# A change to a kernel

A Trainium2 kernel in raw Bass. Each change is traced through the code before it is run; then its result is given, and at the end why.

## The inputs

From the reference program:

~~~python
D_MODEL = 1024
BATCH = 1
SEQ = 512
DEPTH = 2
DEC_BATCH = 8
DEC_SEQ = 8
PAST_LEN = 4096
PAGE_SIZE = 128
N_MIXERS = 2
N_HEADS = 4
DK = D_MODEL // 8
DV = D_MODEL // 4
QK_W = N_HEADS * DK
V_W = N_HEADS * DV
CONV_W = 4
GATE_RANK = 16
GLA_NORMALIZER = 16.0
D_FF = ((8 * D_MODEL // 3 + 255) // 256) * 256
MLSTM_CHUNK = 64
GLA_CHUNK = 32
N_MLSTM = (DEPTH + 1) // 2
N_GLA = DEPTH // 2
EPS = 1e-6
kernel_name = 'hybrid_mlstm_gla_macaron_step'
_drawn_inputs = setup_inputs
def setup_inputs(seed: int = 0) -> dict:
    key = jax.random.key(seed)
    ks = jax.random.split(key, 24)
    nrm = lambda k, shape, s: jax.random.normal(k, shape, jnp.float32) * s
    mlstm_in_w = 2 * QK_W + 2 * V_W + 2 * N_HEADS
    gla_in_w = 2 * QK_W + 2 * V_W + GATE_RANK
    f_bias = jnp.linspace(3.0, 6.0, N_HEADS, dtype=jnp.float32)[None, :] + nrm(ks[15], (N_MLSTM, N_HEADS), 0.01)
    return {
        'x_prompt': nrm(ks[0], (BATCH, SEQ, D_MODEL), 1.0),
        'x_sample': nrm(ks[1], (DEC_BATCH, DEC_SEQ, D_MODEL), 1.0),
        'state_mlstm_C': nrm(ks[2], (N_MLSTM, DEC_BATCH, N_HEADS, DK, DV), 0.5),
        'state_mlstm_n': nrm(ks[3], (N_MLSTM, DEC_BATCH, N_HEADS, DK), 0.5),
        'state_mlstm_m': nrm(ks[4], (N_MLSTM, DEC_BATCH, N_HEADS), 0.5),
        'state_mlstm_conv': nrm(ks[5], (N_MLSTM, DEC_BATCH, CONV_W - 1, 2 * QK_W), 1.0),
        'state_gla_S': nrm(ks[6], (N_GLA, DEC_BATCH, N_HEADS, DK, DV), 0.5),
        'norm_w': 1.0 + nrm(ks[7], (DEPTH, 3, D_MODEL), 0.02),
        'final_norm_w': 1.0 + nrm(ks[8], (D_MODEL,), 0.02),
        'ffn_w_gate': nrm(ks[9], (DEPTH, 2, D_MODEL, D_FF), D_MODEL ** -0.5),
        'ffn_w_up': nrm(ks[10], (DEPTH, 2, D_MODEL, D_FF), D_MODEL ** -0.5),
        'ffn_w_down': nrm(ks[11], (DEPTH, 2, D_FF, D_MODEL), D_FF ** -0.5),
        'mlstm_w_in': nrm(ks[12], (N_MLSTM, D_MODEL, mlstm_in_w), D_MODEL ** -0.5),
        'mlstm_conv_w': nrm(ks[13], (N_MLSTM, CONV_W, 2 * QK_W), CONV_W ** -0.5),
        'mlstm_conv_b': nrm(ks[14], (N_MLSTM, 2 * QK_W), 0.01),
        'mlstm_b_i': nrm(ks[16], (N_MLSTM, N_HEADS), 0.1),
        'mlstm_b_f': f_bias,
        'mlstm_hnorm_w': 1.0 + nrm(ks[17], (N_MLSTM, V_W), 0.02),
        'mlstm_w_out': nrm(ks[18], (N_MLSTM, V_W, D_MODEL), V_W ** -0.5),
        'gla_w_in': nrm(ks[19], (N_GLA, D_MODEL, gla_in_w), D_MODEL ** -0.5),
        'gla_w_a2': nrm(ks[20], (N_GLA, GATE_RANK, QK_W), GATE_RANK ** -0.5),
        'gla_b_a': nrm(ks[21], (N_GLA, QK_W), 0.01),
        'gla_hnorm_w': 1.0 + nrm(ks[22], (N_GLA, V_W), 0.02),
        'gla_w_out': nrm(ks[23], (N_GLA, V_W, D_MODEL), V_W ** -0.5),
    }
def setup_inputs(seed=0):
    import zlib
    import numpy as np
    out = dict(_drawn_inputs(seed))
    spreads = {}
    factors = {'final_norm_w': 2.995, 'mlstm_hnorm_w': 3.27, 'gla_b_a': 8.0, 'gla_hnorm_w': 6.328}
    for name, (base, spread) in spreads.items():
        noise = np.random.default_rng([zlib.crc32(name.encode()), seed]).standard_normal(out[name].shape)
        drawn = base * np.exp(spread * noise) if base else spread * noise
        out[name] = __import__('jax').numpy.asarray(drawn.astype(out[name].dtype))
    for name, factor in factors.items():
        out[name] = (out[name] * factor).astype(out[name].dtype)
    return out
~~~

## The kernel

This version passes the check below. Parts that the changes do not touch are left out, as marked.

~~~python
import concourse.bass as bass
from concourse import mybir
from contextlib import ExitStack
import numpy as np
D_MODEL = 1024
SEQ, DEC_BATCH, DEC_SEQ = 512, 8, 8
N_HEADS, DK, DV = 4, 128, 256
CONV_W = 4
GATE_RANK = 16
GLA_NORMALIZER = 16.0
D_FF = 2816
EPS = 1e-6
P = 128
SAMPLE = DEC_BATCH * DEC_SEQ
TOK = SAMPLE + SEQ
HALF_TOK = TOK // 2
# ... lines 17 to 20 left out
TILE_AT = [0] + [SAMPLE + P * c for c in range(N_CH)]
# ... lines 22 to 30 left out
def schedule():
    out, pair, hidden, seven = [], 0, 0, 0
    for layer in range(2):
        for part in ("a", "mixer", "b"):
            norm = 3 * layer + ("a", "mixer", "b").index(part)
            if part == "mixer":
                for kind, pairs in (("QK", 4), ("MIX", 8), ("OUT", 4)):
                    out.append(dict(kind=kind, pairs=pairs, base=pair, mixer=layer, norm=norm, k=KT_X))
                    pair += pairs
                continue
# ... lines 41 to 49 stand in the diff
    return out, pair
PHASES, N_PAIRS = schedule()
def constants():
    s, t = np.arange(P)[:, None], np.arange(P)[None, :]
    ident = np.eye(P, dtype=np.float32)
    ones = np.ones((P, P), np.float32)
    causal = np.where(s <= t, 0.0, NEG).astype(np.float32)
    same = (s // DEC_SEQ == t // DEC_SEQ) & (s <= t)
    causal_s = np.where(same, 0.0, NEG).astype(np.float32)[:, :SAMPLE]
# ... lines 59 to 74 left out
GATES = F_AT + N_HEADS
G_LOW = KT_X * GATES
# ... lines 77 to 88 left out
def program(nc, io):
# ... lines 90 to 92 left out
    with ctx:
        def sb(name, shape, dt=f32):
            return ctx.enter_context(nc.sbuf_tensor(name, shape, dt))
        def sem(name):
            return ctx.enter_context(nc.semaphore(name))
# ... lines 98 to 107 left out
        th_hi = inner.enter_context(nc.sbuf_tensor("th_hi", [P, 4, 4, HALF_TOK], f32r))
        inner.close()
        v_tok = sb("v_tok", [P, TT, N_HEADS * DV])
        scratch = sb("scratch", [P, 10, TOK])
# ... lines 112 to 139 left out
        th_lo = inner.enter_context(nc.sbuf_tensor("th_lo", [P, 4, 4, HALF_TOK], f32r))
# ... lines 141 to 156 left out
        def T(i):
            return scratch[:, i, :]
        def T2(i):
            return scratch[:, i:i + 2, :]
# ... lines 161 to 179 left out
        def conv_out_at(m):
            at = (m % 3) * (N_HEADS * TOK // 3)
            return og[:, N_HEADS:KT_X, :].rearrange("p a n -> p (a n)")[:, at:at + CONV_OUT]
# ... lines 183 to 190 left out
        def late_weights(tensor, pp, blk, n):
            at = (2 * (pp - 2) + blk) * n
            return tensor[:, :, :].rearrange("p k n -> p (k n)")[:, at:at + n]
        def unit(buf, half, u):
            return buf[:, 2 * half + u // 2, u % 2 * UNIT:(u % 2 + 1) * UNIT]
        def raw_tiles(half, blk, odd):
            return raw[:, 2 * half + blk, :].rearrange("p (k o n) -> p k o n", o=2, n=P)[:, :, odd, :]
# ... lines 198 to 202 left out
        FIRST, SECOND = slice(0, HALF_TOK), slice(HALF_TOK, TOK)
        P1_COPY, U2_COPY, U4_COPY = T(3)[:, FIRST], T(3)[:, SECOND], T(4)[:, FIRST]
# ... lines 205 to 207 left out
        norm_in, const_in, state_in, state_out, out_done = (sem(n) for n in (
            "norm_in", "const_in", "state_in", "state_out", "out_done"))
# ... lines 210 to 215 left out
        even_ready, u_sum, u_hi_done, u_lo_done, gate_ready, up_ready = (sem(n) for n in (
            "even_ready", "u_sum", "u_hi_done", "u_lo_done", "gate_ready", "up_ready"))
# ... lines 218 to 242 left out
        final_ready, dve_chain, act_chain = sem("final_ready"), sem("dve_chain"), sem("act_chain")
# ... lines 244 to 247 left out
        def _(sp):
            def block_source(ph, i, s):
                if ph["kind"] == "G":
                    w = io["w_gate"] if s % 2 == 0 else io["w_up"]
                    m = ph["ffn"] * (D_FF // P) + ph["k0"] + 2 * i + s // 2
                    return w[bass.ds(m, 1), :, :]
                if ph["kind"] == "D":
                    m = ph["ffn"] * KT_X + 4 * i + s
# ... lines 256 to 280 left out
            def mlstm_loads(base):
# ... lines 282 to 284 left out
                for row, src in enumerate((T(6), T(7), T(3))):
# ... lines 286 to 350 left out
            for j, ph in enumerate(PHASES):
# ... lines 352 to 366 left out
        def _(pe):
            def split_product(out, w_pair, x_pair, first, last):
                (wh, wl), (xh, xl) = w_pair, x_pair
                for j, (a, b) in enumerate(((wh, xh), (wh, xl), (wl, xh))):
                    for o, c in out:
                        ins = nc.tensor.matmul(o, a, b[:, c] if c is not None else b,
                                               start=first and j == 0, stop=last and j == 2)
                return ins
            def src_waits(ph):
                if ph["kind"] == "D":
                    return [(0, hl_ready, ph["hidden"] - 1), (ph["k"] - 1, hl_ready, ph["hidden"])]
# ... lines 378 to 406 left out
            def seven_pair(ph, i, half):
                m = 2 * i + half
                pair, w, b = ph["base"] + m, ph["seven"] + m, 4 * half
                even, odd = (lambda buf, k: buf[:, 2 * k, :]), (lambda buf, k: buf[:, 2 * k + 1, :])
                def product(u, bank, right, first):
                    for k in range(KT_X // 2):
                        ws = slice(k * P, (k + 1) * P)
                        wh, wl = unit(w_hi, half, u)[:, ws], unit(w_lo, half, u)[:, ws]
                        xh, xl = right(k)
                        for j, (left, b_) in enumerate(((wh, xh), (wh, xl), (wl, xh))):
                            ins = nc.tensor.matmul(ps[:, bank, FIRST], left, b_, start=first and k == 0 and j == 0,
                                                   stop=k == KT_X // 2 - 1 and j == 2, skip_group_check=True)
                    return ins
                def x_tiles(pick, c):
                    return lambda k: (half_of(pick(xn_hi, k), c), half_of(pick(xn_lo, k), c))
                def t_tiles(t):
                    return lambda k: (th_hi[:, t, k, :], th_lo[:, t, k, :])
                if ph["group"]:
                    pe.wait_ge(t_lo_done, 8 * (ph["ffn"] + 1))
                else:
                    pe.wait_ge(u_lo_done, 4 * (ph["ffn"] + 1))
                pe.wait_ge(unit_lo, 5 * w + 1)
                product(0, b + 1, x_tiles(even, 0), True).then_inc(product_done, 1)
                pe.wait_ge(lo_done, 2 * pair + 1)
                product(1, b, x_tiles(odd, 0), True).then_inc(product_done, 1)
                pe.wait_ge(unit_lo, 5 * w + 2)
                pe.wait_ge(copy_done, 3 * w + 1)
                product(2, b + 1, t_tiles(1), False).then_inc(product_done, 1)
                pe.wait_ge(unit_lo, 5 * w + 3)
                product(3, b + 2, t_tiles(2), True).then_inc(product_done, 1)
                pe.wait_ge(unit_lo, 5 * w + 4)
                pe.wait_ge(copy_done, 3 * w + 2)
                product(0, b + 1, t_tiles(0), False).then_inc(product_done, 1)
                pe.wait_ge(lo_done, 2 * pair + 2)
                product(1, b + 3, t_tiles(3), True).then_inc(product_done, 1)
                pe.wait_ge(unit_lo, 5 * w + 5)
                pe.wait_ge(copy_done, 3 * w + 3)
                return product(2, b + 1, x_tiles(odd, 1), False)
# ... lines 445 to 452 left out
            def phase(ph):
                consumer = ph["kind"] == "G" and ph["group"] == 0
                def iteration(i, first_norm=False, bank_wait=True, by_bank=(), seven=()):
                    for half in range(2):
                        pair = ph["base"] + 2 * i + half
                        if bank_wait:
                            pe.wait_ge(psum_free, pair - 1)
                        ins = seven_pair(ph, i, half) if half in seven else feature_pair(ph, i, half, half in by_bank)
                        if first_norm and half == 0:
                            ins = token_sums(ph["norm"])
                        ins.then_inc(pe_done, 1)
# ... lines 464 to 470 stand in the diff
                        iteration(i, seven=(0, 1) if ph["kind"] == "G" else ())
            def pairwise(bank, bank_s, left, right):
                for c in range(N_CH):
                    ts = slice(SAMPLE + c * P, SAMPLE + (c + 1) * P)
                    ins = nc.tensor.matmul(ps[:, bank, c * P:(c + 1) * P], left[:, ts], right[:, ts],
                                           start=True, stop=True)
                if bank_s is not None:
                    ins = nc.tensor.matmul(ps[:, bank_s, 0:P], left[:, 0:P], right[:, 0:P], start=True, stop=True)
# ... lines 479 to 499 left out
            def sample_pieces(mixer, h, bank):
                def at(i, n):
# ... lines 502 to 505 left out
                return at
            def early_gates(mixer, base):
                pe.wait_ge(psum_free, base)
                pe.wait_ge(gate_lo_done, 1)
                for k in range(KT_X):
                    at = k * GATES if mixer == 0 else G_LOW + k * GATE_RANK
                    gs = slice(at, at + P)
# ... lines 513 to 516 left out
            def mix_qk(ph):
                base, mixer = ph["base"], ph["mixer"]
                def decay_logits(h, bank):
                    for j, (a, b) in enumerate(PIECES):
# ... lines 521 to 550 left out
            def rstd_columns(ph):
# ... lines 552 to 554 left out
                for tt, at in enumerate(TILE_AT):
                    ins = nc.tensor.matmul(ps[:, 3, tt:tt + 1], rstd[0:1, at:at + P], ones[0:1, 0:1],
                                           start=True, stop=True)
                ins.then_inc(rt_done, 1)
            def o_part(ph, h, blk, kh, piece=None):
# ... lines 560 to 570 left out
                for k in range(4 * kh, 4 * kh + 4):
# ... lines 572 to 574 left out
                    if piece is not None:
                        piece(k % 4, 4)
            def v_tile(ph, h, tt, piece=None):
# ... lines 578 to 587 left out
                out, at = ps[:, tt // 2, (tt % 2) * 256:(tt % 2) * 256 + 256], TILE_AT[tt]
                for k in range(KT_X):
                    ws = slice(k * P, (k + 1) * P)
                    xs = slice(at, at + P)
                    for j, (a, b) in enumerate(((xn_hi, w_hi), (xn_lo, w_hi), (xn_hi, w_lo))):
# ... lines 593 to 599 left out
                    if piece is not None:
# ... lines 601 to 635 left out
            def mlstm_mix(ph):
                base = ph["base"]
                def gate_columns():
                    pe.wait_ge(rexp_done, 1)
                    pe.wait_ge(psum_free, base)
                    for tt, at in enumerate(TILE_AT):
                        n = P if tt else SAMPLE
                        for j, r in enumerate((4, 5)):
                            ins = nc.tensor.matmul(ps[0:n, 7, 8 * tt + 4 * j:8 * tt + 4 * j + 4],
                                                   T(r)[0:N_HEADS, at:at + n], ident[0:N_HEADS, 0:N_HEADS],
# ... lines 646 to 738 left out
            def first_out(ph, sums, tails):
# ... lines 740 to 745 left out
                sums()
# ... lines 747 to 752 left out
            def gla_mix(ph):
# ... lines 754 to 833 left out
                for h in range(2):
                    at = 1 if h == 0 else 2
                    o_part(ph, h + 1, 0, 0)
                    updates_of(h), level(h + 2, at)
                    o_part(ph, h + 1, 0, 1)
                    level(h + 2, at + 1)
                    o_part(ph, h + 1, 1, 0, sample_part(h, 4))
                    level(h + 2, at + 2)
                    o_part(ph, h + 1, 1, 1)
                    sample_updates_of(h, 0, 4), level(h + 2, at + 3)
                    v_tile(ph, h + 1, 0)
                    sample_updates_of(h, 1, 4), level(h + 2, at + 4)
                    v_tile(ph, h + 1, 1)
                    prompt_out(h), level(h + 2, at + 5)
# ... lines 848 to 887 left out
            def last_down(ph):
                base, n = ph["base"], ph["k"] * P
                def sums(c):
# ... lines 891 to 909 left out
                pe.wait_ge(hl_ready, ph["hidden"] - 1)
                piece(0, early)
                piece(1, early)
                pe.wait_ge(hl_ready, ph["hidden"])
                piece(0, last).then_inc(pe_done, 1)
                piece(1, last).then_inc(pe_done, 1)
                for j in range(2, 8):
                    pe.wait_ge(psum_free, base + j - 2)
                    piece(j, range(ph["k"])).then_inc(pe_done, 1)
                    if j == 4:
                        sums(0)
                sums(1)
# ... lines 922 to 934 left out
        def _(act):
            chain = [0]
            def own(ins):
                chain[0] += 1
                ins.then_inc(act_chain, 1)
                act.wait_ge(act_chain, chain[0])
            def split(ph, i, half, first=False):
# ... lines 942 to 944 left out
                for blk in range(2):
                    slot = 2 * half + blk
                    act.wait_ge(raw_full[slot], 8 * (pair - half) + 16)
                    nc.scalar.activation(w_hi[:, slot, :], raw[:, slot, :], ACT.Copy).then_inc(hi_done, 1)
            def split_next(j, i, half):
                ph = PHASES[j]
                if half == 0:
                    split(ph, i, 1, first=j == 0 and i is 0)
                elif isinstance(i, int) and 2 * i + 2 == ph["pairs"]:
                    if j + 1 < len(PHASES):
                        split(PHASES[j + 1], 0, 0)
                else:
                    split(ph, i + 1, 0)
            def unit_high(half, u, src):
                return nc.scalar.activation(by_tile(unit(w_hi, half, u)), src, ACT.Copy)
            def weights_high(ph, i, half):
                pair = ph["base"] + 2 * i + half
                act.wait_ge(pe_done, pair - 1)
                act.wait_ge(raw_full[2 * half], 8 * (pair - half) + 16)
                unit_high(half, 0, raw_tiles(half, 0, 0)).then_inc(unit_hi, 1)
                unit_high(half, 1, raw_tiles(half, 0, 1)).then_inc(hi_done, 1)
            def sums_high(ph, i, half):
                w = ph["seven"] + 2 * i + half
                act.wait_ge(sum_ready, 4 * w + 3)
                unit_high(half, 2, by_tile(S2)).then_inc(unit_hi, 1)
                unit_high(half, 3, by_tile(S3)).then_inc(unit_hi, 1)
            def product_copy(dst, half):
                return nc.scalar.activation(dst, ps[:, 4 * half + 1, FIRST], ACT.Copy).then_inc(copy_done, 1)
            def seven_start(ph, i, half):
                w = ph["seven"] + 2 * i + half
                act.wait_ge(product_done, 6 * w + 1)
                product_copy(P1_COPY, half)
                unit_high(half, 0, by_tile(S1)).then_inc(unit_hi, 1)
            def seven_rest(j, ph, i, half, last):
                pair, w = ph["base"] + 2 * i + half, ph["seven"] + 2 * i + half
# ... lines 980 to 985 left out
                if not last:
                    weights_high(ph, *step(i, half))
# ... lines 988 to 991 left out
                else:
                    sums_high(ph, *step(i, half))
            def seven_rows(ph, i, half, last):
                m = 2 * i + half
                w, pair, q = ph["seven"] + m, ph["base"] + m, ph["hidden"] + m
                if ph["group"]:
                    act.wait_ge(part_ready, 4 * w + 1)
                    nc.scalar.activation(T(0)[:, FIRST], T(0)[:, FIRST], ACT.Silu)
                    act.wait_ge(pe_done, pair + 1)
                    nc.scalar.activation(T(0)[:, SECOND], ps[:, 4 * half + 1, FIRST], ACT.Silu).then_inc(gate_done, 1)
                else:
                    act.wait_ge(gate_ready, ph["scaled"] + m + 1)
                    nc.scalar.activation(T(0), T(0), ACT.Silu).then_inc(gate_done, 1)
                if not last:
                    seven_start(ph, *step(i, half))
                act.wait_ge(psum_free, pair + 1)
                nc.scalar.activation(h_hi[:, bass.ds(m, 1), :].rearrange("p o t -> p (o t)"), T(2), ACT.Copy)\
                    .then_inc(hh_done, 1)
            def t_high(ph, pp):
                n = 8 * ph["ffn"] + 2 * pp
                act.wait_ge(t_ready, n + 1)
                nc.scalar.activation(xn_hi[:, 2 * pp:2 * pp + 2, :], T2(3), ACT.Copy).then_inc(t_hi_done, 1)
                act.wait_ge(t_ready, n + 2)
                nc.scalar.activation(th_hi[:, :, pp, :], T2(5).rearrange("p a (c n) -> p (a c) n", c=2), ACT.Copy)\
                    .then_inc(t_hi_done, 1)
            def xn_high(norm, m):
                nc.scalar.activation(xn_hi[:, m, :], x[:, m, :], ACT.Copy, scale=norm_w[:, norm, m:m + 1])\
                    .then_inc(xn_hi_done, 1)
            def squares(norm, pp):
                if pp >= 2:
                    act.wait_ge(ssq_done, 4 * norm + pp - 1)
                nc.scalar.activation(T2(5) if pp == 0 else T2(3), x[:, 2 * pp:2 * pp + 2, :], ACT.Square)\
# ... lines 1024 to 1027 left out
            def evac_g(ph, i, half, between=None):
                m = 2 * i + half
                q = ph["plain"] + m
                act.wait_ge(tg_ready, q + 1)
                nc.scalar.activation(T(0), T(0), ACT.Silu).then_inc(silu_done, 1)
                if between:
                    between()
                act.wait_ge(h_ready, q + 1)
                nc.scalar.activation(h_hi[:, bass.ds(m, 1), :].rearrange("p o t -> p (o t)"), T(2), ACT.Copy)\
                    .then_inc(hh_done, 1)
            def u_even(ph, pp):
                act.wait_ge(ssq_done, 4 * ph["norm"] + 3)
                if pp >= 2:
                    act.wait_ge(u_sum, 4 * ph["ffn"] + pp - 1)
                nc.scalar.activation(T(3 + pp % 2), x[:, 2 * pp, :], ACT.Copy,
# ... lines 1043 to 1049 stand in the diff
                def seven_half(i, half, last=False):
                    seven_rest(j, ph, i, half, last)
                    seven_rows(ph, i, half, last)
                if ph["group"]:
                    seven_start(ph, 0, 0)
                    with act.Fori(0, n - 1) as i:
                        seven_half(i, 0)
                        seven_half(i, 1)
                else:
                    split_next(j, 0, 0)
                    u_even(ph, 0)
                    u_even(ph, 1)
                    u_high(ph, 0)
# ... lines 1063 to 1081 stand in the diff
            def d_phase(j, ph):
                for pp in range(4):
                    if pp == 3 and not ph["last"]:
                        weights_high(PHASES[j + 1], 0, 0)
                        sums_high(PHASES[j + 1], 0, 0)
                    else:
                        split_next(j, pp // 2, pp % 2)
                    if ph["group"] == 0:
                        for n in ((0, 1), (2,), (3,), ())[pp]:
# ... lines 1091 to 1098 left out
            def gates_copy(mixer):
                act.wait_ge(gates_done, mixer + 1)
                n, dst = (GATES, T(8)) if mixer == 0 else (GATE_RANK, T(2))
                nc.scalar.activation(two(dst[0:n, :]), ps[0:n, 4:6, 0:HALF_TOK], ACT.Copy).then_inc(gates_copied, 1)
            def mlstm_conv(base):
                def first_tap(m):
# ... lines 1105 to 1114 left out
                    nc.scalar.activation(conv_out[:, w, 0, :], buf[:, CONV_OUT:CONV_ALL], ACT.Copy)
                    nc.scalar.activation(conv_out[:, w, 1:, :], conv_seq(buf)[:, :, DEC_SEQ:CONV_S], ACT.Copy)\
# ... lines 1117 to 1123 left out
            def mlstm_qk(j, ph):
# ... lines 1125 to 1133 left out
                own(nc.scalar.activation(T(5)[R], T(5)[R], ACT.Exp))
# ... lines 1135 to 1153 left out
            def take_stage(mixer, h, bank):
                u = N_HEADS * mixer + h
                act.wait_ge(stage_done, u + 1)
                nc.scalar.activation(staged(mixer), ps[:, bank, :].rearrange("p (i n) -> p i n", n=DV), ACT.Copy)\
                    .then_inc(stage_taken, 1)
            def sample_squares(mixer, h, bank):
                act.wait_ge(ht_s_ready, N_HEADS * mixer + h + 1)
                nc.scalar.activation(T2(5)[:, :, 0:SAMPLE], two(ps[:, bank, 0:2 * SAMPLE]), ACT.Square)\
                    .then_inc(hsq_s_done, 1)
            def prompt_squares(mixer, h):
                act.wait_ge(ht_ready, N_HEADS * mixer + h + 1)
                nc.scalar.activation(T2(5)[:, :, SAMPLE:TOK], ps[:, 4:6, :], ACT.Square).then_inc(hsq_done, 1)
            def high_values(mixer, h):
# ... lines 1167 to 1171 left out
                for r in (0, SAMPLE):
                    nc.scalar.activation(vs_hi[r:r + SAMPLE, :], v_tok[0:SAMPLE, 0, h * DV:(h + 1) * DV], ACT.Copy)\
                        .then_inc(vs_hi_done, 1)
            def root(mixer, h):
                act.wait_ge(hvar_ready, N_HEADS * mixer + h + 1)
                own(nc.scalar.activation(T(9), T(9), ACT.Ln))
                nc.scalar.activation(T(9), T(9), ACT.Exp, scale=-0.5).then_inc(hr_ready, 1)
            def high(mixer, h):
                act.wait_ge(y_ready, N_HEADS * mixer + h + 1)
                nc.scalar.activation(y_hi_of(h), T2(7), ACT.Copy).then_inc(y_hi, 1)
# ... lines 1182 to 1244 left out
            def decay_parts(heads):
                for h in heads:
# ... lines 1247 to 1250 left out
                    for j, (a, b) in enumerate(PIECES):
# ... lines 1252 to 1258 left out
                own(ins)
# ... lines 1260 to 1265 left out
            def gla_qk(j, ph):
                for pp in range(4):
                    split_next(j, pp // 2, pp % 2)
# ... lines 1269 to 1313 left out
            def mix_out(j, ph):
                norm = ph["norm"] + 1
                for pp in range(4):
                    if pp:
                        split_next(j, pp // 2, pp % 2)
# ... lines 1319 to 1322 left out
            def last_down(j, ph):
                base, n = ph["base"], ph["k"] * P
                def late_split(pp):
                    act.wait_ge(pe_done, base)
                    for blk in range(2):
                        slot = 2 * (pp % 2) + blk
                        act.wait_ge(raw_full[slot], 8 * (base + 2) + 16)
                        nc.scalar.activation(late_weights(xn_hi, pp, blk, n), raw[:, slot, 0:n], ACT.Copy)\
                            .then_inc(hi_done, 1)
                def half_squares(i):
# ... lines 1333 to 1336 left out
                    nc.scalar.activation(half_of(T2(5) if pp == 0 else T2(3), c), half_of(x[:, 2 * pp:2 * pp + 2, :], c),
# ... lines 1338 to 1352 left out
            nc.scalar.activation(rstd[SAMPLE:P, 0:1], vs_lo[SAMPLE:P, 0:1].bitcast(f32), ACT.Copy)
# ... lines 1354 to 1364 left out
            nc.scalar.activation(gate_hi[:, :], gate_raw, ACT.Copy).then_inc(gate_hi_done, 1)
            act_phases = {"G": g_phase, "D": d_phase, "OUT": mix_out}
            act_mixers = {"QK": (mlstm_qk, gla_qk), "MIX": (mlstm_mix, gla_mix)}
            for j, ph in enumerate(PHASES):
# ... lines 1369 to 1375 left out
        def _(pool):
            G = nc.gpsimd
            G.memset(vs_lo[SAMPLE:P, :].bitcast(f32), 0.0).then_inc(zero_done, 1)
            for u in range(2 * N_HEADS):
# ... lines 1380 to 1385 left out
                G.tensor_tensor(vs_lo[0:SAMPLE, :], v_tok[0:SAMPLE, 0, hs], vs_hi[0:SAMPLE, :].bitcast(f32), ALU.subtract)\
# ... lines 1387 to 1390 left out
                G.tensor_tensor(k_hl[SAMPLE:P, :], k_tok_s[:, :], k_hl[0:SAMPLE, :].bitcast(f32), ALU.subtract)\
# ... lines 1392 to 1402 left out
        def _(dve):
            V = nc.vector
            chain = [0]
            def own(ins):
                chain[0] += 1
                ins.then_inc(dve_chain, 1)
                dve.wait_ge(dve_chain, chain[0])
            def split(ph, i, half, blocks=range(2)):
                pair = ph["base"] + 2 * i + half
                for blk in blocks:
                    slot = 2 * half + blk
                    dve.wait_ge(hi_done, 2 * pair + blk + 1)
                    V.tensor_tensor(w_lo[:, slot, :], raw[:, slot, :], w_hi[:, slot, :].bitcast(f32),
                                    ALU.subtract).then_inc(lo_done, 1)
            def split_next(j, i, half):
                ph = PHASES[j]
                if half == 0:
                    split(ph, i, 1)
                elif isinstance(i, int) and 2 * i + 2 == ph["pairs"]:
                    if j + 1 < len(PHASES):
                        split(PHASES[j + 1], 0, 0)
                else:
                    split(ph, i + 1, 0)
            def unit_low(half, u, src):
                return V.tensor_tensor(by_tile(unit(w_lo, half, u)), src, by_tile(unit(w_hi, half, u)).bitcast(f32),
                                       ALU.subtract)
            def sum_3(ph, i, half):
# ... lines 1430 to 1432 left out
                V.tensor_tensor(by_tile(S3), raw_tiles(half, 0, 0), raw_tiles(half, 1, 0), ALU.subtract)\
                    .then_inc(sum_ready, 1)
            def sum_1(ph, i, half):
                w = ph["seven"] + 2 * i + half
# ... lines 1437 to 1440 left out
            def sum_2(ph, i, half):
                dve.wait_ge(sum_ready, 4 * (ph["seven"] + 2 * i + half) + 2)
                V.tensor_tensor(by_tile(S2), by_tile(S1), raw_tiles(half, 0, 0), ALU.subtract).then_inc(sum_ready, 1)
            def sum_4(ph, i, half):
                m = 2 * i + half
                dve.wait_ge(sum_ready, 4 * (ph["seven"] + m) + 3)
                V.tensor_tensor(by_tile(S4), raw_tiles(half, 0, 1), by_tile(S2), ALU.subtract).then_inc(sum_ready, 1)
                dve.wait_ge(hi_done, 2 * (ph["base"] + m) + 1)
                unit_low(half, 1, raw_tiles(half, 0, 1)).then_inc(lo_done, 1)
            def sums_low(ph, i, half):
                w = ph["seven"] + 2 * i + half
# ... lines 1452 to 1455 left out
            def part(dst, half, bank, copy):
                return V.tensor_tensor(dst, ps[:, 4 * half + bank, FIRST], copy, ALU.add).then_inc(part_ready, 1)
            def rows_scale(ph, i, half):
                m = 2 * i + half
                dve.wait_ge(part_ready, 4 * (ph["seven"] + m) + 4)
                V.tensor_tensor(T(0)[:, FIRST], T(0)[:, FIRST], rstd[:, FIRST], ALU.mult)
                dve.wait_ge(pe_done, ph["base"] + m + 1)
                V.tensor_tensor(T(0)[:, SECOND], ps[:, 4 * half + 1, FIRST], rstd[:, SECOND], ALU.mult)\
                    .then_inc(gate_ready, 1)
                V.tensor_tensor(T(1), T(1), rstd[:, :], ALU.mult).then_inc(up_ready, 1)
            def rows_product(ph, i, half):
                m = 2 * i + half
                w = ph["seven"] + m
                dve.wait_ge(gate_done, w + 1)
                if ph["group"]:
                    dve.wait_ge(part_ready, 4 * w + 4)
                else:
                    dve.wait_ge(up_ready, ph["scaled"] + m + 1)
                V.tensor_tensor(T(2), T(0), T(1), ALU.mult).then_inc(psum_free, 1)
            def rows_low(ph, i, half):
                m = 2 * i + half
                dve.wait_ge(psum_free, ph["base"] + m + 1)
                dve.wait_ge(hh_done, ph["hidden"] + m + 1)
                hh = h_hi[:, bass.ds(m, 1), :].rearrange("p o t -> p (o t)").bitcast(f32)
                V.tensor_tensor(h_lo[:, bass.ds(m, 1), :].rearrange("p o t -> p (o t)"), T(2), hh, ALU.subtract)\
                    .then_inc(hl_ready, 1)
            def seven_pair(j, ph, i, half, before, last):
                pair, w = ph["base"] + 2 * i + half, ph["seven"] + 2 * i + half
                after = step(i, half)
                if before and ph["group"] == 0:
                    rows_scale(ph, *before)
                if not last:
                    dve.wait_ge(unit_lo, 5 * w + 3)
                    sum_3(ph, *after)
                if before:
                    rows_product(ph, *before)
                dve.wait_ge(sum_ready, 4 * w + 4)
                dve.wait_ge(unit_hi, 5 * w + 4)
                unit_low(half, 0, by_tile(S1)).then_inc(unit_lo, 1)
                if before:
                    rows_low(ph, *before)
                dve.wait_ge(hi_done, 2 * pair + 2)
                unit_low(half, 1, raw_tiles(half, 1, 1)).then_inc(lo_done, 1)
                dve.wait_ge(copy_done, 3 * w + 1)
                dve.wait_ge(product_done, 6 * w + 2)
                part(T(0)[:, FIRST], half, 0, P1_COPY)
                dve.wait_ge(unit_hi, 5 * w + 5)
                unit_low(half, 2, by_tile(S4)).then_inc(unit_lo, 1)
                if not last:
                    dve.wait_ge(unit_lo, 5 * w + 4)
                    sum_1(ph, *after)
                    sum_2(ph, *after)
                dve.wait_ge(copy_done, 3 * w + 2)
                dve.wait_ge(product_done, 6 * w + 4)
                part(T(4)[:, SECOND], half, 2, U2_COPY)
                if not last:
                    dve.wait_ge(unit_lo, 5 * w + 5)
                    sum_4(ph, *after)
                dve.wait_ge(copy_done, 3 * w + 3)
                part(T(1)[:, SECOND], half, 2, U4_COPY)
                if last:
                    split(PHASES[j + 1], 0, 0, (0,))
                else:
                    sums_low(ph, *after)
                dve.wait_ge(product_done, 6 * w + 6)
                dve.wait_ge(part_ready, 4 * w + 2)
# ... lines 1522 to 1542 stand in the diff
                dve.wait_ge(u_sum, n + 1)
# ... lines 1544 to 1550 stand in the diff
                n = 8 * ph["ffn"] + 2 * pp
                xs = slice(2 * pp, 2 * pp + 2)
                even, odd = T(3), T(4)
                if pp:
                    dve.wait_ge(t_lo_done, n)
                own(V.tensor_tensor(T2(3), xn_hi[:, xs, :].bitcast(f32), xn_lo[:, xs, :].bitcast(f32), ALU.add))
                V.tensor_tensor(T2(3), T2(3), bcast_mid(rstd[:, :], 2), ALU.mult).then_inc(t_ready, 1)
                dve.wait_ge(t_ready, n + 1)
                own(V.tensor_tensor(T(5)[:, FIRST], even[:, SECOND], even[:, FIRST], ALU.subtract))
                V.tensor_tensor(T(6)[:, FIRST], odd[:, SECOND], even[:, SECOND], ALU.subtract)
                own(V.tensor_tensor(T(5)[:, SECOND], odd[:, SECOND], T(5)[:, FIRST], ALU.subtract))
                V.tensor_tensor(T(6)[:, SECOND], odd[:, FIRST], T(5)[:, SECOND], ALU.subtract).then_inc(t_ready, 1)
                dve.wait_ge(t_hi_done, n + 1)
                V.tensor_tensor(xn_lo[:, xs, :], T2(3), xn_hi[:, xs, :].bitcast(f32), ALU.subtract)\
# ... lines 1565 to 1567 left out
                V.tensor_tensor(th_lo[:, :, pp, :], T2(5).rearrange("p a (c n) -> p (a c) n", c=2),
                                th_hi[:, :, pp, :].bitcast(f32), ALU.subtract).then_inc(t_lo_done, 1)
            def xn_low(norm, m):
                dve.wait_ge(xn_hi_done, KT_X * norm + m + 1)
                V.scalar_tensor_tensor(xn_lo[:, m, :], x[:, m, :], norm_w[:, norm, m:m + 1],
                                       xn_hi[:, m, :].bitcast(f32), ALU.mult, ALU.subtract).then_inc(xn_ready, 1)
            def add_squares(norm, pp):
                dve.wait_ge(sq_done, 4 * norm + pp + 1)
                if pp:
                    if pp > 1:
                        dve.wait_ge(ssq_done, 4 * norm + pp - 1)
                    V.tensor_tensor(T2(5), T2(5), T2(3), ALU.add).then_inc(ssq_done, 1)
# ... lines 1580 to 1582 left out
            def norm_variance():
                own(V.tensor_scalar(T(7).rearrange("p (j n) -> p j n", j=3), ps[:, 0:3, HALF_TOK:HALF_TOK + 192],
# ... lines 1585 to 1589 left out
            def evac_g(ph, i, half):
                m = 2 * i + half
                q = ph["plain"] + m
                pair = ph["base"] + m
                b = 4 * half
                V.tensor_tensor(cut2(T(0)), ps[:, b:b + 2, 0:HALF_TOK], cut2(rstd[:, :]), ALU.mult)\
                    .then_inc(tg_ready, 1)
                V.tensor_tensor(cut2(T(1)), ps[:, b + 2:b + 4, 0:HALF_TOK], cut2(rstd[:, :]), ALU.mult)\
                    .then_inc(psum_free, 1)
                dve.wait_ge(psum_free, pair + 1)
                dve.wait_ge(silu_done, q + 1)
                V.tensor_tensor(T(2), T(0), T(1), ALU.mult).then_inc(h_ready, 1)
                dve.wait_ge(hh_done, ph["hidden"] + m + 1)
                hh = h_hi[:, bass.ds(m, 1), :].rearrange("p o t -> p (o t)").bitcast(f32)
                V.tensor_tensor(h_lo[:, bass.ds(m, 1), :].rearrange("p o t -> p (o t)"), T(2), hh, ALU.subtract)\
                    .then_inc(hl_ready, 1)
            def g_phase(j, ph):
                n = ph["pairs"] // 2
                if ph["group"]:
                    seven_pair(j, ph, 0, 0, None, False)
                    seven_pair(j, ph, 0, 1, (0, 0), False)
                    with dve.Fori(1, n - 1) as i:
# ... lines 1612 to 1631 stand in the diff
                    rows_scale(ph, n - 1, 1)
                rows_product(ph, n - 1, 1)
                rows_low(ph, n - 1, 1)
            def add_to_x(ph, pp, scale, final):
                dve.wait_ge(pe_done, ph["base"] + pp + 1)
                b = 4 * (pp % 2)
                xs = x[:, 2 * pp:2 * pp + 2, :].rearrange("p m (c n) -> p (m c) n", c=2)
                ins = V.scalar_tensor_tensor(xs, ps[:, b:b + 4, 0:HALF_TOK], scale, xs, ALU.mult, ALU.add)
# ... lines 1640 to 1642 left out
            def d_phase(j, ph):
                for pp in range(4):
# ... lines 1645 to 1651 left out
                    else:
                        split_next(j, pp // 2, pp % 2)
                    if ph["group"] == 0:
# ... lines 1655 to 1665 left out
            def log_sigmoid_out(out, z, t):
                return V.scalar_tensor_tensor(out, z, 0.0, t, ALU.min, ALU.subtract)
            def row_logits():
# ... lines 1669 to 1672 left out
                own(V.tensor_tensor(z, raw_f, rstd[F_AT:F_AT + N_HEADS, :], ALU.mult))
                V.tensor_scalar(ig, ig, gate_bias[:, 0:1], None, ALU.add)
                own(V.tensor_scalar(z, z, gate_bias[:, 1:2], None, ALU.add))
                log_sigmoid_in(z, t).then_inc(rz_ready, 1)
            def row_sums():
# ... lines 1678 to 1680 left out
                own(log_sigmoid_out(z, z, t))
                b, g = t, z
                own(V.tensor_tensor_scan(b, reset[R], z, 0.0, ALU.mult, ALU.add))
                own(V.tensor_tensor(g, ig, b, ALU.subtract))
                own(V.tensor_copy(d0[:, 0:SAMPLE], g[:, 0:SAMPLE]))
                own(V.tensor_tensor(samples(d0)[:, :, 0], samples(g)[:, :, 0], m_in[:, :], ALU.max))
                own(V.memset(d0[:, SAMPLE:], 0.0))
                own(V.tensor_copy(chunks(d0)[:, 1:, 0], chunks(b)[:, 0:N_CH - 1, P - 1]))
            def row_maxima():
# ... lines 1690 to 1693 left out
                own(V.tensor_tensor_scan(big_m[:, SAMPLE:], d0[:, SAMPLE:], g[:, SAMPLE:], 0.0, ALU.add, ALU.max))
                own(V.tensor_tensor(tmp[:, 0:N_CH], chunks(big_m)[:, :, P - 1], chunks(b)[:, :, P - 1], ALU.add))
# ... lines 1696 to 1700 left out
                own(V.tensor_copy(chunks(w_row)[:, 1:, :], bcast(tmp[:, 0:N_CH - 1], P)))
                V.tensor_scalar(m_row, big_m, -1.0, None, ALU.mult)
                V.tensor_tensor(w_row, w_row, big_m, ALU.subtract)
                own(V.scalar_tensor_tensor(floor, b, -1.0, big_m, ALU.mult, ALU.subtract))
                V.tensor_scalar(floor, floor, LOG_D_MAX, None, ALU.min)
                for part, n in ((samples, DEC_SEQ), (chunks, P)):
                    ins = V.tensor_tensor(part(sc), part(g), bcast(part(big_m)[:, :, n - 1], n), ALU.subtract)
# ... lines 1708 to 1720 left out
            def taps(m):
                dve.wait_ge(tap_done, m + 1)
                out, w = conv_out_at(m), m // 2 + N_HEADS * (m % 2)
                for tap in range(1, CONV_W):
                    ins = V.scalar_tensor_tensor(out, conv_buf[:, m % 4, tap:tap + CONV_OUT],
                                                 conv_w[:, w, tap:tap + 1], out, ALU.mult, ALU.add)
                    if tap < CONV_W - 1:
                        own(ins)
# ... lines 1729 to 1758 left out
            def gla_qk(j, ph):
                for pp in range(4):
                    split_next(j, pp // 2, pp % 2)
# ... lines 1762 to 1802 left out
            def prompt_states(mixer, h):
                for c in range(N_CH):
# ... lines 1805 to 1812 left out
                    if c < N_CH - 1:
                        own(ins)
                return ins
            def take_sample(mixer, h, bank):
# ... lines 1817 to 1821 left out
                V.tensor_tensor(T2(7)[:, :, 0:SAMPLE], two(ps[:, bank, 0:2 * SAMPLE]),
                                og[:, 2 * h:2 * h + 2, 0:SAMPLE], ALU.mult).then_inc(ht_s_ready, 1)
            def take_prompt(mixer, h):
# ... lines 1825 to 1827 left out
                V.tensor_tensor(T2(7)[:, :, SAMPLE:TOK], ps[:, 4:6, :], og[:, 2 * h:2 * h + 2, SAMPLE:TOK],
# ... lines 1829 to 1844 left out
            def low(mixer, h):
                dve.wait_ge(y_hi, N_HEADS * mixer + h + 1)
                V.tensor_tensor(y_lo_of(h), T2(7), y_hi_of(h).bitcast(f32), ALU.subtract).then_inc(y_lo, 1)
            def mlstm_mix(j, ph):
# ... lines 1849 to 1856 left out
                def exponents(h):
# ... lines 1858 to 1861 left out
                    for c in range(N_CH):
                        at = TILE_AT[1 + c]
                        ins = V.scalar_tensor_tensor(e[:, c * P:(c + 1) * P], bc_m[:, at:at + P],
# ... lines 1865 to 1884 left out
                def take_updates(h):
# ... lines 1886 to 1890 left out
                    own(prompt_states(0, h))
                    for c in range(N_CH):
                        upd = ps[:, 6, c:c + 1]
                        if c == 0:
                            own(V.tensor_copy(n_state[:, 0:1], upd))
                        else:
                            own(V.scalar_tensor_tensor(n_state[:, c:c + 1], n_state[:, c - 1:c],
# ... lines 1898 to 1900 left out
                    own(V.tensor_tensor(n_out[:, h, 1:], n_in[:, h, :], decays[:, h, 0:DEC_BATCH], ALU.mult))
# ... lines 1902 to 1975 left out
            def gla_mix(j, ph):
# ... lines 1977 to 2039 left out
                for h in range(2):
                    at = 1 if h == 0 else 2
                    split_at(V_AT[1][h + 1])
                    take_updates(h), take_level(h + 2, at)
                    take_o(ph, h + 1, 0)
                    take_level(h + 2, at + 1)
                    take_sample(1, h, 4), take_level(h + 2, at + 2)
                    take_o(ph, h + 1, 1)
                    take_sample_updates(1, h, 0, 4), take_level(h + 2, at + 3)
                    split_at(V_AT[1][h + 1] + 1)
                    take_sample_updates(1, h, 1, 4), take_level(h + 2, at + 4)
                    take_v(ph, h + 1, 0)
                    take_prompt(1, h), take_level(h + 2, at + 5)
# ... lines 2053 to 2089 left out
            def mix_out(j, ph):
                norm = ph["norm"] + 1
                for pp in range(4):
                    if pp:
                        split_next(j, pp // 2, pp % 2)
# ... lines 2095 to 2098 left out
            def last_down(j, ph):
                base, n = ph["base"], ph["k"] * P
                def late_split(pp):
                    for blk in range(2):
                        slot = 2 * (pp % 2) + blk
                        dve.wait_ge(hi_done, 2 * (base + pp) + blk + 1)
                        V.tensor_tensor(late_weights(xn_lo, pp, blk, n), raw[:, slot, 0:n],
                                        late_weights(xn_hi, pp, blk, n).bitcast(f32), ALU.subtract).then_inc(lo_done, 1)
# ... lines 2107 to 2112 left out
                def half_sum(i):
                    c, pp = i // 4, i % 4
                    dve.wait_ge(sq_done, 4 * (N_NORMS - 1) + i + 1)
                    if pp:
                        if pp > 1:
                            dve.wait_ge(ssq_done, SSQ_LAST + 4 * c + pp - 1)
                        t = half_of(T2(5), c)
                        V.tensor_tensor(t, t, half_of(T2(3), c), ALU.add).then_inc(ssq_done, 1)
# ... lines 2121 to 2124 left out
                def half_variance(c):
                    t = half_of(T(7), c)
                    dve.wait_ge(fsum_done, c + 1)
                    own(V.tensor_scalar(t, ps[:, 6 + c, 0:HALF_TOK], 1.0 / D_MODEL, EPS, ALU.mult, ALU.add))
# ... lines 2129 to 2163 left out
            V.tensor_tensor(gate_lo[:, :], gate_raw, gate_hi[:, :].bitcast(f32), ALU.subtract).then_inc(gate_lo_done, 1)
# ... lines 2165 to 2225 left out
    for group in (arrays, small):
# ... lines 2227 to 2247 left out
~~~

## The check

Each version is built for the chip and then run in the instruction-level simulator with its race detector on. The run must end, and the outputs must be finite and agree with the reference within bounds. A version can fail by a data race, a semaphore race, a deadlock, NaN or inf, wrong values, a read of memory that it has not written, or a refusal by the build. The simulator fills memory that was never written with NaN and refuses most reads of bytes that still belong to an earlier tile. The race detector takes semaphore waits and drains, with what follows from them, as order. Queue order serves between TensorE's matmuls and transposes, except in the row-tile case below; on another engine it does not order a compute instruction's write after an earlier compute instruction's read, whatever the distance. It also counts as data races, when nothing orders them, two engines on one PSUM bank and 32-partition quadrant, reads included; two matmuls from different row tiles of one tiling mode into one bank and quadrant; and two Pool instructions in which different Q7 cores both read or both write the same 16 partitions, the cores being counted from each operand's start partition. A wait on an engine's compute instruction covers its earlier compute instructions. Most reads of SBUF or PSUM bytes last written under another tensor's name are refused, padding included.

## Change 1, to the kernel above

~~~diff
--- before.py
+++ after.py
@@ -41,9 +41,9 @@
             ffn = 2 * layer + (part == "b")
             for g, (k0, k) in enumerate(GROUPS):
                 out.append(dict(kind="G", pairs=k, base=pair, ffn=ffn, norm=norm, k=KT_X, k0=k0,
-                                group=g, hidden=hidden, seven=seven - (0 if g else 5), plain=5 * ffn,
-                                scaled=3 * ffn - 5))
-                pair, hidden, seven = pair + k, hidden + k, seven + (k if g else k - 5)
+                                group=g, hidden=hidden, seven=seven - (0 if g else 4), plain=4 * ffn,
+                                scaled=4 * ffn - 4))
+                pair, hidden, seven = pair + k, hidden + k, seven + (k if g else k - 4)
                 out.append(dict(kind="D", pairs=4, base=pair, ffn=ffn, norm=norm, k=k, k0=k0,
                                 group=g, hidden=hidden, last=g == len(GROUPS) - 1))
                 pair += 4
@@ -464,7 +464,7 @@
                 if consumer:
                     iteration(0, first_norm=True, bank_wait=ph["base"] > 0, by_bank=(1,))
                     iteration(1)
-                    iteration(2, seven=(1,))
+                    iteration(2, seven=(0, 1))
                     iteration(3, seven=(0, 1))
                 else:
                     with pe.Fori(0, ph["pairs"] // 2) as i:
@@ -1043,7 +1043,7 @@
                                      scale=norm_w[:, ph["norm"], 2 * pp:2 * pp + 1]).then_inc(even_ready, 1)
             def u_high(ph, pp):
                 act.wait_ge(u_sum, 4 * ph["ffn"] + pp + 1)
-                nc.scalar.activation(th_hi[:, :, pp, :], T2(0).rearrange("p a (c n) -> p (a c) n", c=2), ACT.Copy)\
+                nc.scalar.activation(th_hi[:, :, pp, :], T2(5 if pp else 0).rearrange("p a (c n) -> p (a c) n", c=2), ACT.Copy)\
                     .then_inc(u_hi_done, 1)
             def g_phase(j, ph):
                 n = ph["pairs"] // 2
@@ -1063,19 +1063,18 @@
                     norm_root(ph["norm"])
                     evac_g(ph, 0, 0)
                     split_next(j, 0, 1)
+                    u_even(ph, 2)
+                    u_high(ph, 1)
                     evac_g(ph, 0, 1)
                     split_next(j, 1, 0)
-                    u_even(ph, 2)
-                    u_high(ph, 1)
-                    evac_g(ph, 1, 0)
-                    split_next(j, 1, 1)
                     u_even(ph, 3)
                     u_high(ph, 2)
-                    evac_g(ph, 1, 1)
+                    evac_g(ph, 1, 0)
+                    weights_high(ph, 2, 0)
                     u_high(ph, 3)
-                    weights_high(ph, 2, 1)
-                    sums_high(ph, 2, 1)
-                    evac_g(ph, 2, 0, lambda: seven_start(ph, 2, 1))
+                    sums_high(ph, 2, 0)
+                    evac_g(ph, 1, 1, lambda: seven_start(ph, 2, 0))
+                    seven_half(2, 0)
                     seven_half(2, 1)
                 seven_half(n - 1, 0)
                 seven_half(n - 1, 1, last=True)
@@ -1522,21 +1521,23 @@
                 part(T(1)[:, FIRST], half, 3, T(4)[:, SECOND])
                 if last:
                     split(PHASES[j + 1], 0, 0, (1,))
-            def sums_early(ph, i, half):
+            def sums_early(ph, i, half, pp):
                 sum_3(ph, i, half)
                 sum_1(ph, i, half)
                 sum_2(ph, i, half)
+                u_low(ph, pp)
                 sum_4(ph, i, half)
                 sums_low(ph, i, half)
             def u_sums(ph, pp):
                 n = 4 * ph["ffn"] + pp
+                at = 5 if pp else 0
                 even, odd, w_odd = T(3 + pp % 2), x[:, 2 * pp + 1, :], norm_w[:, ph["norm"], 2 * pp + 1:2 * pp + 2]
                 dve.wait_ge(even_ready, n + 1)
-                own(V.tensor_tensor(T(0)[:, FIRST], even[:, SECOND], even[:, FIRST], ALU.subtract))
-                V.scalar_tensor_tensor(T(1)[:, FIRST], odd[:, SECOND], w_odd, even[:, SECOND], ALU.mult, ALU.subtract)
-                own(V.scalar_tensor_tensor(T(0)[:, SECOND], odd[:, SECOND], w_odd, T(0)[:, FIRST], ALU.mult,
+                own(V.tensor_tensor(T(at)[:, FIRST], even[:, SECOND], even[:, FIRST], ALU.subtract))
+                V.scalar_tensor_tensor(T(at + 1)[:, FIRST], odd[:, SECOND], w_odd, even[:, SECOND], ALU.mult, ALU.subtract)
+                own(V.scalar_tensor_tensor(T(at)[:, SECOND], odd[:, SECOND], w_odd, T(at)[:, FIRST], ALU.mult,
                                            ALU.subtract))
-                V.scalar_tensor_tensor(T(1)[:, SECOND], odd[:, FIRST], w_odd, T(0)[:, SECOND], ALU.mult,
+                V.scalar_tensor_tensor(T(at + 1)[:, SECOND], odd[:, FIRST], w_odd, T(at)[:, SECOND], ALU.mult,
                                        ALU.subtract).then_inc(u_sum, 1)
             def u_low(ph, pp):
                 n = 4 * ph["ffn"] + pp
@@ -1544,7 +1545,7 @@
                 dve.wait_ge(u_hi_done, n + 1)
                 if pp == 0 and ph["ffn"] % 2:
                     dve.wait_ge(state_out, 32 * N_HEADS * (ph["ffn"] // 2 + 1))
-                V.tensor_tensor(th_lo[:, :, pp, :], T2(0).rearrange("p a (c n) -> p (a c) n", c=2),
+                V.tensor_tensor(th_lo[:, :, pp, :], T2(5 if pp else 0).rearrange("p a (c n) -> p (a c) n", c=2),
                                 th_hi[:, :, pp, :].bitcast(f32), ALU.subtract).then_inc(u_lo_done, 1)
                 dve.wait_ge(u_lo_done, n + 1)
             def t_sums(ph, pp):
@@ -1612,20 +1613,23 @@
                         seven_pair(j, ph, i, 0, (i - 1, 1), False)
                         seven_pair(j, ph, i, 1, (i, 0), False)
                 else:
-                    for m, sums in enumerate((0, None, 1, 2, 3)):
+                    for m in range(4):
                         i, half = m // 2, m % 2
-                        if m < 4:
+                        if m < 3:
                             split_next(j, i, half)
-                        if sums is not None:
-                            u_sums(ph, sums)
-                            u_low(ph, sums)
-                        if m == 4:
-                            sums_early(ph, 2, 1)
+                        if m == 2:
+                            u_low(ph, 1)
+                        u_sums(ph, m)
+                        if m in (0, 2):
+                            u_low(ph, m)
+                        if m == 3:
+                            sums_early(ph, 2, 0, m)
                         dve.wait_ge(pe_done, ph["base"] + m + 1)
                         if m == 0:
                             norm_rstd(ph["norm"])
                         evac_g(ph, i, half)
-                    seven_pair(j, ph, 2, 1, None, False)
+                    seven_pair(j, ph, 2, 0, None, False)
+                    seven_pair(j, ph, 2, 1, (2, 0), False)
                 seven_pair(j, ph, n - 1, 0, (n - 2, 1), False)
                 seven_pair(j, ph, n - 1, 1, (n - 1, 0), True)
                 if ph["group"] == 0:
~~~

### Trace

1. Hunks in order.
   - `schedule()`: `seven - (0 if g else 4)`, `plain=4 * ffn`, `scaled=4 * ffn - 4`, and `k - 4`. These feed the thresholds of the product, copy, unit, sum, part, gate and tg/h semaphores.
   - PE `phase`: `iteration(2, seven=(0, 1))`, so pair 4 (banks 0-3) becomes a seven pair.
   - ACT `u_high`: reads `T2(5 if pp else 0)`.
   - ACT `g_phase`: the `u_even`/`u_high` calls move, `weights_high`/`sums_high` go to (2, 0), and `seven_half(2, 0)` is added.
   - DVE `sums_early`: takes `pp` and runs `u_low` before `sum_4`. `u_sums` and `u_low` use T(5), T(6) for pp > 0.
   - DVE `g_phase`: four plain pairs, then seven pairs (2,0) and (2,1).

2. Counts. The code around the group-0 phase treats it as n = 4, eight pairs.
   - Plain pairs are m = 0..3, so tg_ready, silu_done and h_ready rise by 4 per ffn. `q + 1` with `plain=4*ffn` gives 4ffn+1..4ffn+4, which is exact.
   - The seven pairs are m = 4..7. w = (seven-4)+4 = seven at the first and seven+3 at the last, then `seven` advances by k-4 = 4. Group 1 starts at the next w.
   - gate_ready and up_ready get four increments per ffn in `rows_scale`. `scaled + m + 1` at m = 4 is 4ffn+1, and at m = 7 it is 4ffn+4.
   - hh_done and hl_ready stay per m. All agree.

3. Splits and hi_done/lo_done.
   - ACT: `split_next` at (0,0), (0,1), (1,0) splits pairs 1, 2, 3, then `weights_high(ph, 2, 0)` serves pair 4.
   - DVE: `if m < 3` splits pairs 1, 2, 3, then `sums_early(ph, 2, 0, m)` serves pair 4.
   - Each seven pair gives one hi_done in `weights_high`. The other is in left-out lines of `seven_rest`, which already served (2,1).
   - `weights_high` waits `pe_done, pair - 1` = base+3, so PE has finished pair 2, the last reader of w slots 0 and 1. That holds.

4. T(5)/T(6) at first use. `squares` and `add_squares` accumulate the norm there. Could `u_sums(1)` overwrite them while the token sums still read?
   - At m = 0 DVE executes `dve.wait_ge(pe_done, ph["base"] + m + 1)`.
   - On PE, `ins = token_sums(ph["norm"])` carries that increment.
   - `u_sums(ph, 1)` comes at m = 1, after it. pp = 0 keeps T(0), T(1), so nothing touches T(5) earlier. `norm_variance` shows T(7) only.

5. T(5)/T(6) through the trips.
   - m = 1: `u_sums(1)` writes T(5), T(6) from T(4), u_sum = 4ffn+2. ACT `u_high(1)` waits that count and copies to th_hi.
   - m = 2: `u_low(1)` waits u_hi_done 4ffn+2, subtracts, and ends with `dve.wait_ge(u_lo_done, n + 1)`. Both readers are finished before `u_sums(2)` rewrites the pair. `u_low(2)` then waits u_hi_done 4ffn+3.
   - m = 3: `u_sums(3)` rewrites after that wait.
   - Inside `u_sums`, T(at) FIRST and SECOND are each written under `own` before they are read. Every write after a read is covered, and no queue order is borrowed.

6. The even tiles.
   - `u_even(2)` writes T(3) after `u_sum >= 4ffn+1`, and `u_sums(0)` was the reader of T(3).
   - `u_even(3)` writes T(4) after 4ffn+2, and its reader was `u_sums(1)`. Moving `u_even(3)` before `evac_g(1, 0)` keeps this wait.
   - Later `P1_COPY` overwrites T(3) FIRST after product_done 6w+1. PE could only reach that product past `pe.wait_ge(u_lo_done, 4 * (ph["ffn"] + 1))`, hence after all `u_sums`. U4_COPY on T(4) follows too.

7. T(0), T(1), T(2).
   - `evac_g(0,0)` writes T(0) after `u_low(0)`, whose closing wait covers the reads.
   - With u values now in T(5), `evac_g(0,1)` follows `evac_g(0,0)` directly on T(0) and T(1). The earlier product read them, and `hh_done` was awaited, which ACT gives only after h_ready.
   - T(2) is rewritten after `dve.wait_ge(psum_free, pair + 1)`, a wait on a DVE instruction later than the h_lo subtract, so that read is covered.
   - `seven_pair(2, 0)` writes T(0) FIRST after `evac_g(1,1)`, where the same chain applies.

8. Can the engines lock around m = 3?
   - DVE: `u_sums(3)` needs even_ready 4ffn+4, which ACT gives before `evac_g(1,0)`. Then sums 3, 1, 2 bring sum_ready to 4w+3.
   - `u_low(3)` needs `u_high(3)`. ACT reaches it after `evac_g(1,0)` (DVE's part is done at m = 2) and `weights_high(2,0)`.
   - `sum_4` needs hi_done 2(base+4)+1, given by that `weights_high`. `sums_high` needs sum_ready 4w+3, already given, and then feeds the left-out waits of `sums_low`.
   - DVE then waits pe_done base+4, plain pair 3, whose operands were split at m = 2. ACT runs silu, then `seven_start(2,0)` on product_done 6w+1.
   - PE pair 4 needs psum_free base+3 (from m = 2), u_lo_done 4(ffn+1) and unit_lo 5w+1. All precede DVE's evacuation of pair 3, and DVE needs `silu_done`, signalled before `between()`, and `hh_done`, signalled after it, where `between()` waits only for that first product. No cycle.

9. PSUM. Pair 4 writes banks 0-3 while DVE may read banks 4-7 for pair 3. Banks 0-3 were released by psum_free base+3, which PE awaits. `seven_start` reads bank 1 after product 1, while the next product writes bank 0. PE returns to bank 1 only after `copy_done, 3 * w + 1`.

10. The seven sequence. `seven_pair(2,0)` has no `before`. It calls `sum_3` and the rest for (2,1), which needs ACT `weights_high`/`sums_high` from `seven_rest(2,0)`. `seven_pair(2,1, before=(2,0))` runs `rows_scale`, `rows_product`, `rows_low`, matched by ACT `seven_rows(2,0)`: gate_ready, silu, `seven_start(2,1)`, psum_free, h_hi. This is the pattern that (3,0) after (2,1) follows, and `step` gives the successor.

11. Where do S1..S4 live? Their definition is in left-out lines. If S1, S2 or S3 lay in T(5) or T(6), sums 3, 1, 2 would overwrite u values before `u_low(3)`, possibly during `u_high(3)`. T(0)-T(4) are taken by rows and copies, leaving T(5)-T(9). Three sums fit T(7)-T(9), with S4 in T(5) or T(6). `u_low` is placed exactly before `sum_4`, which suits that layout. The printed lines do not settle it.

12. SP reload of raw slots 0 and 1 after pair 4. The waits are left out. Group 1 already reloads half 0 behind seven pairs, but whether group 0 shares that code is not visible.

13. th_hi and th_lo. `u_high(1)` moves earlier but still follows `u_high(0)` in the same buffer, and the state_out wait stays at pp = 0 ahead of every other th_lo write. Sizes and operand kinds are unchanged.

14. Weighing. No printed line shows a fault. The riskiest new access is the reuse of T(5)/T(6), closed at the start by the pe_done wait of m = 0 and between pieces by `dve.wait_ge(u_lo_done, n + 1)`. What remains is the unseen place of S1..S3, where a race would come first. The forecast is a pass.

Verdict before the run: it passes the check (chance of passing: 79 in 100).

### Result

The version passed the check.

## Why change 1 passed

A near version failed with a data race:

~~~text
RaceCondition: Single-core race (core 0)
WRITE(scratch) without proper synchronization with prior op READ(scratch) which is PE instruction #97, but this WRITE is only synchronized with PE instructions through #0.
Prior Instruction I-1582 :  PE Matmult wait:S[const_in]>=176 out=[dt.float32@ps_set+288:[[4096, 128], [1, 192]]] in=[dt.float32@scratch_set+2880:[[5760, 128], [1, 192]], dt.float32@cst_set+128:[[1096, 128], [1, 128]]] start_tensor_calc=True stop_tensor_calc=True tile_size=(128, 128) tile_position=(0, 0) 
[cut]
~~~

From that version to this one:

~~~diff
--- before.py
+++ after.py
@@ -1044,5 +1044,5 @@
             def u_high(ph, pp):
                 act.wait_ge(u_sum, 4 * ph["ffn"] + pp + 1)
-                nc.scalar.activation(th_hi[:, :, pp, :], T2(5).rearrange("p a (c n) -> p (a c) n", c=2), ACT.Copy)\
+                nc.scalar.activation(th_hi[:, :, pp, :], T2(5 if pp else 0).rearrange("p a (c n) -> p (a c) n", c=2), ACT.Copy)\
                     .then_inc(u_hi_done, 1)
             def g_phase(j, ph):
@@ -1531,11 +1531,12 @@
             def u_sums(ph, pp):
                 n = 4 * ph["ffn"] + pp
+                at = 5 if pp else 0
                 even, odd, w_odd = T(3 + pp % 2), x[:, 2 * pp + 1, :], norm_w[:, ph["norm"], 2 * pp + 1:2 * pp + 2]
                 dve.wait_ge(even_ready, n + 1)
-                own(V.tensor_tensor(T(5)[:, FIRST], even[:, SECOND], even[:, FIRST], ALU.subtract))
-                V.scalar_tensor_tensor(T(6)[:, FIRST], odd[:, SECOND], w_odd, even[:, SECOND], ALU.mult, ALU.subtract)
-                own(V.scalar_tensor_tensor(T(5)[:, SECOND], odd[:, SECOND], w_odd, T(5)[:, FIRST], ALU.mult,
+                own(V.tensor_tensor(T(at)[:, FIRST], even[:, SECOND], even[:, FIRST], ALU.subtract))
+                V.scalar_tensor_tensor(T(at + 1)[:, FIRST], odd[:, SECOND], w_odd, even[:, SECOND], ALU.mult, ALU.subtract)
+                own(V.scalar_tensor_tensor(T(at)[:, SECOND], odd[:, SECOND], w_odd, T(at)[:, FIRST], ALU.mult,
                                            ALU.subtract))
-                V.scalar_tensor_tensor(T(6)[:, SECOND], odd[:, FIRST], w_odd, T(5)[:, SECOND], ALU.mult,
+                V.scalar_tensor_tensor(T(at + 1)[:, SECOND], odd[:, FIRST], w_odd, T(at)[:, SECOND], ALU.mult,
                                        ALU.subtract).then_inc(u_sum, 1)
             def u_low(ph, pp):
@@ -1545,5 +1546,5 @@
                 if pp == 0 and ph["ffn"] % 2:
                     dve.wait_ge(state_out, 32 * N_HEADS * (ph["ffn"] // 2 + 1))
-                V.tensor_tensor(th_lo[:, :, pp, :], T2(5).rearrange("p a (c n) -> p (a c) n", c=2),
+                V.tensor_tensor(th_lo[:, :, pp, :], T2(5 if pp else 0).rearrange("p a (c n) -> p (a c) n", c=2),
                                 th_hi[:, :, pp, :].bitcast(f32), ALU.subtract).then_inc(u_lo_done, 1)
                 dve.wait_ge(u_lo_done, n + 1)
~~~

The place most easily broken is `scratch` T(5), which the token sums still read while `u_sums` starts. The message's PE matmul reads `scratch_set+2880` with a row of 5760. Ten tiles share the row, so each is 576 wide and 2880 is the start of T(5). Its output `ps_set+288` is 192 wide, which matches `ps[:, 0:3, HALF_TOK:HALF_TOK + 192]` in `norm_variance`.

In the near version `u_sums(ph, 0)` wrote T(5) and T(6) at m = 0, before `dve.wait_ge(pe_done, ph["base"] + m + 1)`. Its only wait on another engine, `even_ready`, comes from ACT and says nothing of PE's reads of the squares. The message does not name the writing instruction. It is likely the first `own(V.tensor_tensor(T(5)[:, FIRST], ...))`.

This version has `at = 5 if pp else 0`, so piece 0 stays in T(0), T(1). Piece 1 is the first to use T(5), at m = 1. By then the m = 0 wait on `pe_done` has passed, and that increment rides on `ins = token_sums(ph["norm"])`. Reuse of T(5) between pieces is held by `dve.wait_ge(u_lo_done, n + 1)` together with `u_hi_done`. The rule is the task's: only waits and drains, with what follows from them, order PE's read before DVE's write.

On a chip. No chip run of this version is shown, and a pass in the simulator leaves that open.

The trace in hindsight. Step 4 decided it: it asked whether `u_sums(1)` could overwrite the squares under the token sums, and closed it with the m = 0 `pe_done` wait and with pp = 0 staying in T(0), T(1). The near version had the same m = 0 wait but lacked the second part: its piece 0 wrote T(5) ahead of that wait. Step 11 rested on left-out lines and a guess about where S1 to S4 lie. Step 12 rested on left-out SP waits, and parts of steps 3 and 8 on left-out lines of `seven_rest` and `sums_low`. The pass settles these doubts for the checker, without showing the layout itself.

To carry over. When a temporary moves to another scratch tile, list the other engines' pending reads of that tile at its first use, and find the wait that covers them. The first trip may need a different tile from the later ones.
